# Modulated RMSNorm, dense and top-k causal attention, gated output projection

A Trainium2 kernel in Tile, and a series of changes to it. Each change is traced through the code, then its result is given.

The kernel normalises `x`, applies a gain and a modulation computed by VectorE from `w_ada_t`, and keeps each of the 16 feature blocks as a high and a low part in `hhi` and `hlo`. A single list, `loads`, streams all weights through four `raw` buffers. ScalarE and VectorE split each piece of `w_in` and `w_out` into `hi` and `lo`, and TensorE accumulates three products per row block and token half in the four `mm` banks, which `evac` empties. Attention heads, the top-k index and the gates are generators that `bg_q` interleaves with the projections, using the other four PSUM banks. Tile places the semaphores from the tile accesses, and `in_order` and the manual dependencies add scheduling order.

## The inputs

The reference program's inputs, by name, type and shape:

~~~text
x: float32 [1, 256, 2048]
c: float32 [1, 2048]
w_ada: float32 [1, 2048, 6144]
b_ada: float32 [1, 6144]
g_norm: float32 [1, 2048]
w_in: float32 [1, 2048, 9296]
q_norm_a: float32 [1, 128]
k_norm_a: float32 [1, 128]
k_norm_idx: float32 [1, 64]
q_norm_b: float32 [1, 128]
k_norm_b: float32 [1, 128]
w_out: float32 [1, 2048, 2048]
~~~

## The kernel

This version passes the check below.

~~~python
from contextlib import ExitStack, contextmanager
import concourse.bass as bass
import concourse.tile as tile
from concourse import mybir
from concourse.masks import make_identity
from concourse._compat import with_exitstack
F32 = mybir.dt.float32
F32R = mybir.dt.float32r
AF = mybir.ActivationFunctionType
ALU = mybir.AluOpType
P = 128
L = 256
D = 2048
KT = D // P
DIN = 9296
HD = 128
EPS = 1e-6
BIG = 2.56e32
NEG = -1e30
DONE = -3e38
TOPK = 64
COLS = {
    "i0": (4096, 384), "i1": (4480, 384), "i2": (4864, 336),
    "qa0": (0, 512), "qa1": (512, 512), "ka0": (1024, 512), "ka1": (1536, 512),
    "va0": (2048, 512), "va1": (2560, 512), "za0": (3072, 512), "za1": (3584, 512),
    "qb0": (5200, 512), "qb1": (5712, 512), "kb0": (6224, 512), "kb1": (6736, 512),
    "vb0": (7248, 512), "vb1": (7760, 512), "zb0": (8272, 512), "zb1": (8784, 512),
}
QUADS = ["b0", "b1", "a0", "a1"]
FINAL = ["i2", "i0", "i1"] + [c + q for q in QUADS for c in "zqkv"]
ORDER = ([c + q for q in QUADS[1:] for c in "zqkv"] + ["i2", "i0", "i1"] + [c + QUADS[0] for c in "zqkv"])
EDGES = [0, 1] + list(range(2, KT + 1, 2))
CHUNKS = list(zip(EDGES, EDGES[1:]))
NC = len(CHUNKS)
ADA_AT, ADA_FIRST, ADA_GAP, ADA_LAG, GATE_AT, GATE_GAP = 4, 4, 5.5, 2, 150, 8
NO_WAIT = mybir.DependencyInfo(mybir.DependencyClass.NoSync, mybir.DependencyReason.DATA)
@with_exitstack
def hybrid_block(ctx: ExitStack, tc: tile.TileContext, x, cols, w_ada_t, w_in, w_out, out):
    nc = tc.nc
    consts = ctx.enter_context(tc.tile_pool(name="consts", bufs=1))
    hp = ctx.enter_context(tc.tile_pool(name="hp", bufs=27))
    up = ctx.enter_context(tc.tile_pool(name="up", bufs=37))
    rawp = ctx.enter_context(tc.tile_pool(name="rawp", bufs=4))
    wsp = ctx.enter_context(tc.tile_pool(name="wsp", bufs=4))
    work = ctx.enter_context(tc.tile_pool(name="work", bufs=2))
    psum = ctx.enter_context(tc.tile_pool(name="psum", bufs=1, space=bass.MemoryType.PSUM))
    def u_tile(name, dt=F32, shape=(P, 512)):
        return up.tile(list(shape), dt, tag="u", name=name)
    def h_tile(name, dt=F32):
        return hp.tile([P, L], dt, tag="h", name=name)
    def mm_tile(name):
        return psum.tile([P, 512], F32, tag="mm", bufs=4, name=name)
    def ps_tile(tag, name):
        return psum.tile([P, 512], F32, tag=tag, bufs=1, name=name)
    last_on = {}
    @contextmanager
    def in_order():
        traced = nc.cur_bb.bb.instructions
        n = len(traced)
        yield
        for ins in traced[n:]:
            if ins.engine in last_on:
                tc.add_manual_dep(ins, last_on[ins.engine].name, NO_WAIT, reason="in_order")
            last_on[ins.engine] = ins
    cc = consts.tile([P, 85], F32, name="cc")
    nc.sync.dma_start(cc, cols)
    ident = consts.tile([P, P], F32, name="ident")
    make_identity(nc, ident)
    mhalf = consts.tile([P, 8], F32, name="mhalf")
    nc.vector.memset(mhalf, -0.5)
    dist_i = work.tile([P, 384], mybir.dt.int32, name="dist_i", tag="at", bufs=4)
    nc.gpsimd.iota(dist_i[:, :P], pattern=[[-1, P]], base=0, channel_multiplier=1)
    nc.gpsimd.iota(dist_i[:, P:], pattern=[[-1, L]], base=P, channel_multiplier=1)
    dist = consts.tile([P, 384], F32, name="dist")
    nc.vector.tensor_copy(dist, dist_i)
    sc = consts.tile([P, 384], F32, name="sc")
    nc.gpsimd.memset(sc, 0.0)
    for lo, n, b in ((0, P, 0), (P, L, P)):
        for tl, fill in ((dist, BIG), (sc, NEG)):
            nc.gpsimd.affine_select(out=tl[:, lo:lo + n], in_=tl[:, lo:lo + n], pattern=[[-1, n]],
                                    compare_op=ALU.is_ge, fill=fill, base=b, channel_multiplier=1)
    dista = consts.tile([P, 384], F32, name="dista")
    c_col, bmod, gcol, bgate = cc[:, 0:16], cc[:, 16:48], cc[:, 48:64], cc[:, 69:85]
    kidx_col = cc[:, 68:69]
    s_col = consts.tile([P, 16], F32, name="s_col")
    tnh = consts.tile([P, 16], F32, name="tnh")
    nc.scalar.activation(tnh, c_col, AF.Tanh, scale=0.5)
    nc.vector.scalar_tensor_tensor(s_col, tnh, 1.0, c_col, op0=ALU.add, op1=ALU.mult)
    nc.vector.tensor_scalar(s_col, s_col, 0.5, None, op0=ALU.mult)
    s_row = consts.tile([P, D], F32, name="s_row")
    for n in range(4):
        pt = mm_tile(f"pts{n}")
        for k in range(4):
            nc.tensor.transpose(pt[:, k * P:(k + 1) * P], s_col[:, 4 * n + k:4 * n + k + 1].to_broadcast([P, P]),
                                ident)
        with in_order():
            nc.vector.tensor_copy(s_row[:, n * 512:(n + 1) * 512], pt)
    for k0, k1 in CHUNKS:
        one = bmod[:, k0 + k1:2 * k1]
        nc.gpsimd.tensor_scalar(one, one, 1.0, None, op0=ALU.add)
    gneg = {}
    for i, g in enumerate("ab"):
        gt = consts.tile([P, 1], F32, name=f"gneg{g}")
        nc.vector.scalar_tensor_tensor(gt, cc[:, 64 + 2 * i:65 + 2 * i], -(HD ** -0.5),
                                       cc[:, 65 + 2 * i:66 + 2 * i], op0=ALU.mult, op1=ALU.mult)
        gneg[g] = gt
    def rsqrt(dst, ssq, n):
        nc.gpsimd.tensor_scalar(dst, ssq, 1.0 / n, EPS, op0=ALU.mult, op1=ALU.add)
        nc.gpsimd.tensor_tensor(dst, dst, mhalf[:, :dst.shape[1]], op=ALU.pow)
    w_in_r = w_in.rearrange("(k p) n -> p k n", p=P)
    w_out_r = w_out.rearrange("(k p) n -> p k n", p=P)
    loads = []
    def ada_loads(c):
        ls = [dict(kind="ada", c=c, col=s * KT + k, to=("mod", c, s * (k1 - k0) + k - k0), h=(0, D))
              for k0, k1 in [CHUNKS[c]] for k in range(k0, k1) for s in range(2)]
        ls[-1]["end"] = c
        return ls
    def w_load(src, g, c0, w, kts, kset, first, last, start, final):
        return dict(kind="w", src=src, g=g, c0=c0, w=w, kts=kts, kset=kset, first=first, last=last,
                    start=start, final=final)
    loads += ada_loads(0)
    half = dict(loads[-1])
    loads[-1]["h"], half["h"], half["to"] = (0, D // 2), (D // 2, D), ("mod", 0, "half")
    del loads[-1]["end"]
    loads.append(half)
    ada = [ld for c in range(1, NC) for ld in ada_loads(c)]
    gates = [dict(kind="ada", col=2 * KT + j, to=("gate", j // 4, j % 4), h=(0, D)) for j in range(KT)]
    for n in range(4):
        gates[4 * n + 3]["end"] = NC + n
    known, ready = CHUNKS[0][1], []
    pos = {g: 0 for g in ORDER}
    n_kt, ada_at, gate_at = 0, ADA_AT, GATE_AT
    def between():
        nonlocal ada_at, gate_at
        if ada and n_kt >= ada_at:
            for _ in range(ADA_FIRST if ada_at == ADA_AT else 1):
                ld = ada.pop(0)
                loads.append(ld)
                if "end" in ld:
                    ready.append((n_kt + ADA_LAG, CHUNKS[ld["end"]][1]))
            ada_at += ADA_GAP
        elif gates and n_kt >= gate_at:
            loads.append(gates.pop(0))
            gate_at += GATE_GAP
    turn = list(ORDER)
    while turn:
        while ready and (ready[0][0] <= n_kt or known == pos[turn[0]]):
            known = ready.pop(0)[1]
            if known == KT:
                turn.sort(key=FINAL.index)
        g = turn.pop(0)
        c0, w = COLS[g]
        seg0, end = pos[g], known
        assert end > seg0
        gs = [c + g[1:] for c in "zqkv"]
        if g[0] == "z" and end == seg0 + 1 and [pos[o] for o in gs] == 4 * [seg0]:
            between()
            turn = [o for o in turn if o not in gs]
            members = [w_load(w_in_r, o, COLS[o][0], 512, [seg0], "h", True, True, seg0 == 0, end == KT)
                       for o in gs]
            loads.append(dict(kind="quad", quad=g[1:], k=seg0, members=members))
            n_kt += 4
            for o in gs:
                pos[o] = end
                if end < KT:
                    turn.append(o)
            continue
        for k in range(seg0, end, 4):
            n = min(4, end - k)
            between()
            loads.append(w_load(w_in_r, g, c0, w, list(range(k, k + n)), "h", k == seg0, k + n == end,
                                seg0 == 0, end == KT))
            n_kt += n * w / 512
        pos[g] = end
        if end < KT:
            turn.append(g)
    loads += gates
    yk = {"b0": range(8, 12), "b1": range(12, 16), "a0": range(0, 4), "a1": range(4, 8)}
    seq = [(0, QUADS[:3]), (1, QUADS[:3]), (0, QUADS[3:]), (1, QUADS[3:]), (2, QUADS), (3, QUADS)]
    for n, qs in seq:
        for q in qs:
            loads.append(w_load(w_out_r, f"o{n}", n * 512, 512, list(yk[q]), "y", q == QUADS[0],
                                q == QUADS[-1], True, True))
    n_start = 2 * CHUNKS[0][1] + 1
    loads.insert(n_start - 1, loads.pop(n_start))
    n_issued = 0
    late = []
    def issue(upto):
        nonlocal n_issued
        while n_issued < min(upto, len(loads)):
            ld = loads[n_issued]
            raw = rawp.tile([P, 2048], F32, tag="raw", name=f"raw{n_issued}")
            if ld["kind"] == "ada":
                h0, h1 = ld["h"]
                ld["v"] = raw[:, :h1 - h0]
                nc.sync.dma_start(ld["v"], w_ada_t[ld["col"] * P:(ld["col"] + 1) * P, h0:h1])
                while late:
                    nc.sync.dma_start(*late.pop(0))
            elif ld["kind"] == "quad":
                q, k = ld["quad"], ld["k"]
                base, off = 0 if q[0] == "a" else COLS["qb0"][0], 512 * int(q[1])
                v = raw.rearrange("p (c n) -> p c n", n=512)
                src = w_in[k * P:(k + 1) * P, base:base + 4096].rearrange("p (c n) -> p c n", n=1024)
                first_c = (COLS[ld["members"][0]["g"]][0] - base - off) // 1024
                if n_issued == n_start - 1:
                    nc.sync.dma_start(v[:, first_c:first_c + 1, :], src[:, first_c:first_c + 1, off:off + 512])
                    rest = [(lo, hi) for lo, hi in ((first_c + 1, 4), (0, first_c)) if hi > lo]
                    late.extend((v[:, lo:hi, :], src[:, lo:hi, off:off + 512]) for lo, hi in rest)
                else:
                    nc.sync.dma_start(v, src[:, :, off:off + 512])
                for m in ld["members"]:
                    c = (COLS[m["g"]][0] - base - off) // 1024
                    m["v"] = v[:, c:c + 1, :]
            else:
                kts, w = ld["kts"], ld["w"]
                v = raw[:, :len(kts) * w].rearrange("p (k n) -> p k n", n=w)
                nc.sync.dma_start(v, ld["src"][:, kts[0]:kts[-1] + 1, ld["c0"]:ld["c0"] + w])
                ld["v"] = v
            n_issued += 1
    mod = {}
    def gemv(ld):
        kind, c, i = ld["to"]
        if (kind, c) not in mod:
            mod[kind, c] = work.tile([P, 8], F32, name=f"m{kind}{c}", tag="m" + kind)
        i = 7 if i == "half" else i
        h0, h1 = ld["h"]
        nc.vector.tensor_tensor_reduce(out=ld["v"], in0=ld["v"], in1=s_row[:, h0:h1], scale=1.0, scalar=0.0,
                                       op0=ALU.mult, op1=ALU.add, accum_out=mod[kind, c][:, i:i + 1])
        if "end" in ld:
            ada_done.append(ld["end"])
    ada_done = []
    subs = []
    for li, ld in enumerate(loads):
        for m in ld.get("members", [ld] if ld["kind"] == "w" else []):
            n = len(m["kts"])
            parts = [(o, min(o + 2, n)) for o in range(0, n, 2)]
            for o, e in parts:
                subs.append(dict(li=li, ld=m, o=o, e=e, first=m["first"] and o == 0, last=m["last"] and e == n))
    next_load = 0
    def cast_hi(j):
        nonlocal next_load
        if j >= len(subs):
            return
        sb = subs[j]
        while next_load <= sb["li"]:
            issue(next_load + 4)
            if loads[next_load]["kind"] == "ada":
                gemv_todo.append(loads[next_load])
            next_load += 1
        flush_gemv()
        ld = sb["ld"]
        v = ld["v"][:, sb["o"]:sb["e"], :]
        n, w = v.shape[1], v.shape[2]
        hi = wsp.tile([P, 2, 512], F32R, tag="wh", name=f"wh{j}")
        nc.scalar.activation(hi[:, :n, :w], v, AF.Copy)
        sb["hi"] = hi
    def cast_lo(j):
        if j >= len(subs):
            return
        sb = subs[j]
        v = sb["ld"]["v"][:, sb["o"]:sb["e"], :]
        n, w = v.shape[1], v.shape[2]
        lo = wsp.tile([P, 2, 512], F32R, tag="wl", name=f"wl{j}")
        nc.vector.tensor_tensor(lo[:, :n, :w], v, sb["hi"][:, :n, :w].bitcast(F32), op=ALU.subtract)
        sb["lo"] = lo
    gemv_todo = []
    def flush_gemv():
        while gemv_todo:
            gemv(gemv_todo.pop(0))
    issue(1)
    xt = []
    for t in range(2):
        for j in range(4):
            xx = u_tile(f"x_{t}_{j}")
            nc.sync.dma_start(xx, x[t * P:(t + 1) * P, j * 512:(j + 1) * 512])
            xt.append(xx)
    ssx = consts.tile([P, 8], F32, name="ssx")
    rx = consts.tile([P, 2], F32, name="rx")
    def x_norm(t):
        for j in range(4):
            junk = work.tile([P, 512], F32, name=f"junkx{t}{j}", tag="big", bufs=2)
            with in_order():
                nc.scalar.activation(junk, xt[4 * t + j], AF.Square, accum_out=ssx[:, 4 * t + j:4 * t + j + 1])
        r = rx[:, t:t + 1]
        with in_order():
            nc.vector.tensor_reduce(r, ssx[:, 4 * t:4 * t + 4], axis=mybir.AxisListType.X, op=ALU.add)
            rsqrt(r, r, D)
    def x_scale(j):
        for t in range(2):
            if j == 0 and t == 1:
                nc.gpsimd.tensor_scalar(xt[4 * t + j], xt[4 * t + j], rx[:, t:t + 1], 0.0, op0=ALU.mult, op1=ALU.add)
            else:
                nc.scalar.activation(xt[4 * t + j], xt[4 * t + j], AF.Copy, scale=rx[:, t:t + 1])
    xnT, ptx = {}, {}
    def x_transpose(k2):
        pt = ptx[k2] = ps_tile(("tr", "s", "pt", "pv")[k2 % 4], f"ptx{k2}")
        for t in range(2):
            for i in range(2):
                k = 2 * k2 + i
                nc.tensor.transpose(pt[:, i * L + t * P:i * L + (t + 1) * P],
                                    xt[4 * t + k // 4][:, (k % 4) * P:(k % 4 + 1) * P], ident)
    def x_gain(k):
        xnT[k] = h_tile(f"xnT{k}")
        nc.scalar.activation(xnT[k], ptx[k // 2][:, k % 2 * L:(k % 2 + 1) * L], AF.Copy, scale=gcol[:, k:k + 1])
    hhi, hlo = {}, {}
    def start_mod():
        m = 2 * CHUNKS[0][1] - 1
        ss = mod["mod", 0]
        nc.vector.tensor_tensor(ss[:, :m], ss[:, :m], bmod[:, :m], op=ALU.add)
    def build_h(b):
        k0, k1 = CHUNKS[b]
        n = k1 - k0
        ss = mod["mod", b]
        if b == 0:
            m = 2 * n - 1
            nc.vector.scalar_tensor_tensor(ss[:, m:m + 1], ss[:, 7:8], ss[:, m:m + 1], bmod[:, m:m + 1],
                                           op0=ALU.add, op1=ALU.add)
        else:
            nc.vector.tensor_tensor(ss[:, :2 * n], ss[:, :2 * n], bmod[:, 2 * k0:2 * k1], op=ALU.add)
        for i in range(n):
            k = k0 + i
            sh, am = ss[:, i:i + 1], ss[:, n + i:n + i + 1]
            hhi[k] = h_tile(f"hhi{k}", F32R)
            if b == 0:
                nc.scalar.activation(hhi[k], xnT[k], AF.Identity, bias=sh, scale=am)
                nc.vector.tensor_scalar(xnT[k], xnT[k], am, sh, op0=ALU.mult, op1=ALU.add)
            else:
                nc.scalar.activation(xnT[k], xnT[k], AF.Identity, bias=sh, scale=am)
                nc.scalar.activation(hhi[k], xnT[k], AF.Copy)
            hlo[k] = h_tile(f"hlo{k}", F32R)
            nc.vector.tensor_tensor(hlo[k], xnT[k], hhi[k].bitcast(F32), op=ALU.subtract)
        yield 0
    gate_bc = {}
    def build_gate(n):
        gz = mod["gate", n]
        nc.vector.tensor_tensor(gz[:, :4], gz[:, :4], bgate[:, 4 * n:4 * n + 4], op=ALU.add)
        pm = ps_tile("pv", f"pgate{n}")
        for k in range(4):
            nc.tensor.transpose(pm[:, k * P:(k + 1) * P], gz[:, k:k + 1].to_broadcast([P, P]), ident)
        gate_bc[n] = u_tile(f"gate{n}")
        nc.scalar.activation(gate_bc[n], pm, AF.Copy)
        yield 0
    proj = {}
    quad = {}
    yT = {}
    kiT = consts.tile([P, L], F32, name="kiT")
    w2 = consts.tile([P, 32], F32, name="w2")
    sm = consts.tile([P, 64], F32, name="sm")
    def idx_k():
        for t in range(2):
            src = proj["i2", t]
            junk = work.tile([P, P], F32, name=f"junki{t}", tag="junk")
            nc.scalar.activation(junk[:, :64], src[:, 256:320], AF.Square, accum_out=sm[:, t:t + 1])
            nc.vector.tensor_scalar(w2[:, 16 * t:16 * t + 16], src[:, 320:336], 2.0 ** -5, None, op0=ALU.mult)
        rsqrt(sm[:, 2:4], sm[:, 0:2], 64)
        yield 0
        kk = work.tile([P, 384], F32, name="kk", tag="at", bufs=4)
        for t in range(2):
            for j in range(2):
                nc.scalar.activation(kk[:, t * P + j * 64:t * P + j * 64 + 64], proj["i2", t][:, 256:320],
                                     AF.Copy, scale=sm[:, 2 + t:3 + t])
        yield 0
        pt = ps_tile("pt", "ptk")
        for t in range(2):
            nc.tensor.transpose(pt[:, t * P:(t + 1) * P], kk[:, t * P:(t + 1) * P], ident)
        nc.scalar.activation(kiT, pt[:, :L], AF.Copy, scale=kidx_col)
        yield 0
    def idx_pair(p):
        yield ("need", [f"i{p // 3}"])
        g, c = f"i{p // 3}", (p % 3) * P
        pt = ps_tile("tr", f"ptq{p}")
        for t in range(2):
            nc.tensor.transpose(pt[:, t * P:(t + 1) * P], proj[g, t][:, c:c + P], ident)
        qi = work.tile([P, L], F32, name=f"qi{p}", tag="qi")
        nc.scalar.activation(qi, pt[:, :L], AF.Copy)
        yield 0
        for j in range(2):
            h = 2 * p + j
            ps = ps_tile("s" if j == 0 else "pv", f"lg{h}")
            r0 = 64 * j
            nc.tensor.matmul(ps[:, :P], qi[r0:r0 + 64, :P], kiT[r0:r0 + 64, :P], start=True, stop=True)
            nc.tensor.matmul(ps[:, P:384], qi[r0:r0 + 64, P:], kiT[r0:r0 + 64, :], start=True, stop=True)
            rl = work.tile([P, 384], F32, name=f"rl{h}", tag="at", bufs=4)
            nc.scalar.activation(rl, ps[:, :384], AF.Relu)
            for t, lo, hi in ((0, 0, P), (1, P, 384)):
                nc.vector.scalar_tensor_tensor(sc[:, lo:hi], rl[:, lo:hi], w2[:, 16 * t + h:16 * t + h + 1],
                                               sc[:, lo:hi], op0=ALU.mult, op1=ALU.add)
        yield 0
    def idx_top():
        m8 = work.tile([P, 16], F32, name="m8", tag="m8")
        for r in range(TOPK // 8):
            for t, lo, hi in ((0, 0, P), (1, P, 384)):
                nc.vector.max(m8[:, 8 * t:8 * t + 8], sc[:, lo:hi])
            for t, lo, hi in ((0, 0, P), (1, P, 384)):
                nc.vector.match_replace(out=sc[:, lo:hi], in_to_replace=m8[:, 8 * t:8 * t + 8],
                                        in_values=sc[:, lo:hi], imm_value=DONE)
            yield 0
        nc.vector.tensor_scalar(dista, sc, DONE * 0.5, BIG, op0=ALU.is_ge, op1=ALU.mult)
        nc.vector.tensor_tensor(dista, dista, dist, op=ALU.add)
        yield 0
    def chain(*gs):
        for g in gs:
            yield from g
    def prep(q, c):
        ssq = quad.setdefault((q, c), work.tile([P, 16], F32, name=f"ss{c}{q}", tag="ss", bufs=3))
        for t in range(2):
            for h in range(4):
                junk = work.tile([P, P], F32, name=f"j{c}{q}{t}{h}", tag="junk")
                nc.scalar.activation(junk, proj[c + q, t][:, h * HD:(h + 1) * HD], AF.Square,
                                     accum_out=ssq[:, 4 * t + h:4 * t + h + 1])
        rsqrt(ssq[:, 8:16], ssq[:, 0:8], HD)
        yield 1
        for t in range(2):
            for h in range(4):
                s = proj[c + q, t][:, h * HD:(h + 1) * HD]
                nc.scalar.activation(s, s, AF.Copy, scale=ssq[:, 8 + 4 * t + h:9 + 4 * t + h])
        yield 0
    def prep_z(q):
        for t in range(2):
            z = proj["z" + q, t]
            th = work.tile([P, 512], F32, name=f"th{q}{t}", tag="big", bufs=2)
            nc.scalar.activation(th, z, AF.Tanh, scale=0.5)
            nc.vector.scalar_tensor_tensor(z, th, 1.0, z, op0=ALU.add, op1=ALU.mult)
            yield 0
    def head(q, h):
        hs = slice(h * HD, (h + 1) * HD)
        hid = int(q[1]) * 4 + h
        name = f"{q}{h}"
        pt = ps_tile("tr", "tr" + name)
        for i, c in enumerate("qk"):
            for t in range(2):
                nc.tensor.transpose(pt[:, i * L + t * P:i * L + (t + 1) * P], proj[c + q, t][:, hs], ident)
        qk = work.tile([P, 512], F32, name="qk" + name, tag="qk", bufs=2)
        nc.vector.tensor_copy(qk[:, :L], pt[:, :L])
        nc.scalar.activation(qk[:, L:], pt[:, L:], AF.Copy, scale=gneg[q[0]])
        nb = work.tile([P, 384], F32, name="nb" + name, tag="nb", bufs=2)
        nc.gpsimd.tensor_scalar(nb, dista if q[0] == "a" else dist, 2.0 ** -(hid + 1), 0.0,
                                op0=ALU.mult, op1=ALU.add)
        yield 1
        ps = ps_tile("s", "s" + name)
        nc.tensor.matmul(ps[:, :P], qk[:, :P], qk[:, L:L + P], start=True, stop=True)
        nc.tensor.matmul(ps[:, P:384], qk[:, P:L], qk[:, L:], start=True, stop=True)
        ns = work.tile([P, 384], F32, name="ns" + name, tag="at", bufs=4)
        st = work.tile([P, 8], F32, name="st" + name, tag="st", bufs=4)
        for t, lo, hi in ((0, 0, P), (1, P, 384)):
            nc.vector.tensor_tensor_reduce(out=ns[:, lo:hi], in0=ps[:, lo:hi], in1=nb[:, lo:hi], scale=1.0,
                                           scalar=3e38, op0=ALU.add, op1=ALU.min, accum_out=st[:, t:t + 1])
        for t, lo, hi in ((0, 0, P), (1, P, 384)):
            nc.scalar.activation(ns[:, lo:hi], ns[:, lo:hi], AF.Exp, bias=st[:, t:t + 1], scale=-1.0,
                                 accum_out=st[:, 2 + t:3 + t])
        yield 1
        yield ("need", ["prepz" + q, "v" + q])
        pp = ps_tile("pt", "pt" + name)
        for i in range(3):
            nc.tensor.transpose(pp[:, i * P:(i + 1) * P], ns[:, i * P:(i + 1) * P], ident)
        pT = work.tile([P, 384], F32, name="pT" + name, tag="pT", bufs=2)
        nc.scalar.activation(pT, pp[:, :384], AF.Copy)
        nc.vector.reciprocal(st[:, 4:6], st[:, 2:4])
        for t in range(2):
            z = proj["z" + q, t][:, hs]
            nc.vector.tensor_scalar(z, z, st[:, 4 + t:5 + t], None, op0=ALU.mult)
        yield 1
        pv = ps_tile("pv", "pv" + name)
        nc.tensor.matmul(pv[:, :L], proj["v" + q, 0][:, hs], pT[:, :L], start=True, stop=False,
                         skip_group_check=True)
        nc.tensor.matmul(pv[:, P:L], proj["v" + q, 1][:, hs], pT[:, L:], start=False, stop=True,
                         skip_group_check=True)
        for t in range(2):
            nc.tensor.transpose(pv[:, L + t * P:L + (t + 1) * P], proj["z" + q, t][:, hs], ident)
        yg = work.tile([P, 512], F32, name="yg" + name, tag="yg", bufs=1)
        nc.scalar.activation(yg[:, :L], pv[:, L:], AF.Copy, scale=0.5)
        nc.vector.tensor_tensor(yg[:, L:], pv[:, :L], yg[:, :L], op=ALU.mult)
        k = (0 if q[0] == "a" else 8) + hid
        y = u_tile(f"yT{k}", F32R, (P, 2, L))
        nc.scalar.activation(y[:, 0, :], yg[:, L:], AF.Copy)
        nc.vector.tensor_tensor(y[:, 1, :], yg[:, L:], y[:, 0, :].bitcast(F32), op=ALU.subtract)
        yT[k] = y
        yield 0
    class Bg:
        def __init__(self):
            self.tasks = []
            self.done = set()
            self.now = 0
        def add(self, gen, mark=None, after=()):
            self.tasks.append(dict(gen=gen, mark=mark, at=self.now, need=set(after)))
        def step(self, budget):
            self.now += 1
            for t in list(self.tasks):
                if budget <= 0:
                    break
                if t["at"] > self.now or not t["need"] <= self.done:
                    continue
                if self.advance(t):
                    budget -= 1
        def advance(self, t):
            try:
                r = next(t["gen"])
            except StopIteration:
                self.tasks.remove(t)
                if t["mark"]:
                    self.done.add(t["mark"])
                return False
            if isinstance(r, tuple):
                t["need"] = set(r[1])
                if t["need"] <= self.done:
                    return self.advance(t)
                return True
            t["at"] = self.now + 1 + r
            return True
        def drain(self, mark):
            while mark not in self.done:
                n = len(self.done)
                before = self.now
                self.now += 1
                for t in list(self.tasks):
                    if t["need"] <= self.done:
                        self.advance(t)
                        if mark in self.done:
                            break
                assert self.now - before < 1000
    bg_q = Bg()
    LA = 2
    def start_gemv(i):
        nonlocal next_load
        issue(i + 4)
        with in_order():
            gemv(loads[i])
        next_load = i + 1
    for i in range(n_start - 1):
        start_gemv(i)
        if i == 0:
            x_norm(0)
            x_norm(1)
            with in_order():
                x_scale(0)
                x_transpose(0)
    issue(n_start + 4)
    next_load = n_start
    with in_order():
        cast_hi(0)
        cast_lo(0)
        x_gain(0)
        start_mod()
        x_scale(1)
        for k in range(1, CHUNKS[0][1]):
            x_gain(k)
    start_gemv(n_start)
    with in_order():
        for k2 in range(1, 4):
            x_transpose(k2)
        for _ in build_h(0):
            pass
    ada_done.remove(0)
    with in_order():
        for j in range(1, LA):
            cast_hi(j)
            cast_lo(j)
        for k in range(CHUNKS[0][1], 4):
            x_gain(k)
        x_scale(2)
        x_scale(3)
    acc_ps = {}
    n_heads = 0
    started = set()
    def evac(ld):
        g, w = ld["g"], ld["w"]
        if ld["kset"] == "h":
            for t in range(2):
                ps = acc_ps.pop((g, t))
                if ld["start"]:
                    proj[g, t] = u_tile(f"p_{g}_{t}")
                    nc.scalar.activation(proj[g, t][:, :w], ps[:, :w], AF.Copy)
                else:
                    nc.vector.tensor_tensor(proj[g, t][:, :w], ps[:, :w], proj[g, t][:, :w], op=ALU.add)
        else:
            n = int(g[1])
            for t in range(2):
                ps = acc_ps.pop((g, t))
                o = xr[n, t]
                w = 256 if n == 3 and t == 1 else 512
                for c in range(0, 512, w):
                    tmp = work.tile([P, 512], F32, name=f"o{n}{t}{c}", tag="big", bufs=2)
                    nc.vector.tensor_tensor(tmp[:, :w], ps[:, c:c + w], gate_bc[n][:, c:c + w], op=ALU.mult)
                    nc.vector.tensor_tensor(o[:, c:c + w], tmp[:, :w], o[:, c:c + w], op=ALU.add)
                    nc.sync.dma_start(out[t * P:(t + 1) * P, n * 512 + c:n * 512 + c + w], o[:, c:c + w])
    xr = {}
    pend = []
    since = 99
    def start_heads(gap):
        nonlocal since
        since += 1
        live = len([1 for tk in bg_q.tasks if tk["mark"] and tk["mark"].startswith("hd")])
        if pend and live < 3 and since >= gap:
            q, h = pend[0]
            need = {"prepq" + q, "prepk" + q} | ({"top"} if q[0] == "a" else set())
            if need <= bg_q.done:
                pend.pop(0)
                bg_q.add(head(q, h), f"hd{q}{h}")
                since = 0
    def group_done(g):
        if g[0] == "i":
            bg_q.done.add(g)
        if g == "i2":
            bg_q.add(chain(idx_k(), *[idx_pair(p) for p in (6, 7, 0, 1, 2, 3, 4, 5)], idx_top()), "top")
        if g[0] in "qk" and g[1] in "ab":
            bg_q.add(prep(g[1:], g[0]), "prep" + g)
        if g[0] == "k" and g[1] in "ab":
            pend.extend((g[1:], h) for h in range(4))
        if g[0] == "v":
            bg_q.done.add(g)
        if g[0] == "z":
            bg_q.add(prep_z(g[1:]), "prepz" + g[1:])
    total = len(subs)
    for j in range(total):
        sb = subs[j]
        ld = sb["ld"]
        if 1 <= j <= 4:
            with in_order():
                x_transpose(3 + j)
                for k in range(3 * j + 1, 3 * j + 4):
                    x_gain(k)
        if ld["kset"] == "h":
            for c, (k0, k1) in enumerate(CHUNKS[1:], 1):
                if k0 <= ld["kts"][-1] and k0 not in hhi:
                    bg_q.drain(f"h{c}")
        if ld["kset"] == "y" and "xload" not in started:
            started.add("xload")
            for n in range(4):
                for t in range(2):
                    xr[n, t] = u_tile(f"xr{n}{t}")
                    nc.scalar.dma_start(xr[n, t], x[t * P:(t + 1) * P, n * 512:(n + 1) * 512])
        cast_hi(j + LA)
        cast_lo(j + LA)
        for c in ada_done:
            if c < NC:
                bg_q.add(build_h(c), f"h{c}")
            else:
                bg_q.add(build_gate(c - NC), f"gate{c - NC}")
        ada_done.clear()
        w = ld["w"]
        g = ld["g"]
        if sb["first"]:
            for t in range(2):
                acc_ps[g, t] = mm_tile(f"mm_{ld['kset']}{ld['kts'][0]}_{g}_{t}")
        if ld["kset"] == "y":
            for k in ld["kts"][sb["o"]:sb["e"]]:
                while k not in yT:
                    bg_q.now += 1
                    for tk in list(bg_q.tasks):
                        if tk["need"] <= bg_q.done:
                            bg_q.advance(tk)
                    start_heads(1)
        ks = list(enumerate(ld["kts"][sb["o"]:sb["e"]]))
        order = [(i, k, t) for t in range(2) for i, k in ks] if sb["last"] else [(i, k, t) for i, k in ks for t in range(2)]
        for i, k, t in order:
            ps = acc_ps[g, t][:, :w]
            ts_ = slice(t * P, (t + 1) * P)
            if ld["kset"] == "h":
                a_hi, a_lo = hhi[k][:, ts_], hlo[k][:, ts_]
            else:
                a_hi, a_lo = yT[k][:, 0, ts_], yT[k][:, 1, ts_]
            st = sb["first"] and i == 0
            en = sb["last"] and i == len(ks) - 1
            nc.tensor.matmul(ps, a_hi, sb["hi"][:, i, :w], start=st, stop=False)
            nc.tensor.matmul(ps, a_hi, sb["lo"][:, i, :w], start=False, stop=False)
            nc.tensor.matmul(ps, a_lo, sb["hi"][:, i, :w], start=False, stop=en)
        if sb["last"]:
            if ld["kset"] == "y":
                bg_q.drain(f"gate{ld['g'][1]}")
            evac(ld)
            if ld["kset"] == "h" and ld["final"]:
                group_done(g)
        start_heads(3)
        bg_q.step(9)
    assert not bg_q.tasks and not pend
def kernel(x, c, w_ada, b_ada, g_norm, w_in, q_norm_a, k_norm_a, k_norm_idx, q_norm_b, k_norm_b, w_out):
    import numpy as np
    import concourse.bacc as bacc
    from concourse.bass_utils import run_bass_kernel_spmd
    def col(a):
        return np.asarray(a).reshape(-1, P).T
    b = np.asarray(b_ada).reshape(3, D)
    bmod = np.concatenate([col(b[i])[:, k0:k1] for k0, k1 in CHUNKS for i in range(2)], axis=1)
    ki = np.asarray(k_norm_idx).reshape(64, 1)
    cols = np.ascontiguousarray(np.concatenate(
        [col(c), bmod, col(g_norm), col(q_norm_a), col(k_norm_a), col(q_norm_b),
         col(k_norm_b), np.concatenate([ki, ki], axis=0), col(b[2])], axis=1))
    arrays = {
        "in_x": np.ascontiguousarray(np.asarray(x).reshape(L, D)),
        "in_cols": cols,
        "in_w_ada_t": np.ascontiguousarray(np.asarray(w_ada).reshape(D, 3 * D).T),
        "in_w_in": np.ascontiguousarray(np.asarray(w_in).reshape(D, DIN)),
        "in_w_out": np.ascontiguousarray(np.asarray(w_out).reshape(D, D)),
    }
    nc = bacc.Bacc("TRN2", target_bir_lowering=False, num_devices=1)
    args = [nc.dram_tensor(n, a.shape, mybir.dt.from_np(a.dtype), kind="ExternalInput").ap()
            for n, a in arrays.items()]
    args.append(nc.dram_tensor("out_0", (L, D), F32, kind="ExternalOutput").ap())
    with tile.TileContext(nc) as tc:
        hybrid_block(tc, *args)
    r = run_bass_kernel_spmd(nc, [arrays], core_ids=[0])
    return r.results[0]["out_0"].reshape(1, L, D)
~~~

## The check

Each version is built for the chip and then run in the instruction-level simulator with its race detector on. The run must end, and the outputs must be finite and agree with the reference within bounds. A version can fail by a data race (a PSUM bank conflict among them), a semaphore race, a deadlock, NaN or inf, wrong values, a read of memory that it has not written, or a refusal by the build. The simulator fills memory that was never written with NaN and refuses most reads of bytes that still belong to an earlier tile. Tile gives a tile its slot at its first write; tiles of one tag take their slots in the order in which the code first writes them, while other ready work may be reordered; a deadlock over slots is found when the kernel is built.

## Change 1, to the kernel above

~~~diff
--- before.py
+++ after.py
@@ -313,10 +313,11 @@
         ss = mod["mod", b]
         if b == 0:
             m = 2 * n - 1
-            nc.vector.scalar_tensor_tensor(ss[:, m:m + 1], ss[:, 7:8], ss[:, m:m + 1], bmod[:, m:m + 1],
-                                           op0=ALU.add, op1=ALU.add)
+            nc.vector.scalar_tensor_tensor(ss[:, m:m + 1], ss[:, 7:8], ss[:, m:m + 1], gcol[:, :1],
+                                           op0=ALU.add, op1=ALU.mult)
         else:
             nc.vector.tensor_tensor(ss[:, :2 * n], ss[:, :2 * n], bmod[:, 2 * k0:2 * k1], op=ALU.add)
+            nc.vector.tensor_tensor(ss[:, n:2 * n], ss[:, n:2 * n], gcol[:, k0:k1], op=ALU.mult)
         for i in range(n):
             k = k0 + i
             sh, am = ss[:, i:i + 1], ss[:, n + i:n + i + 1]
~~~

The change multiplies the scale columns of `mod` by `gcol` in `build_h`, and for the first chunk this multiplication takes the place of adding `bmod`. Two things are to be checked: whether `gcol` enters each `hhi` and `hlo` tile exactly once, counting `x_gain`, and whether the first chunk's scale column in `ss` receives its `bmod` term exactly once, counting `start_mod`.

`x_gain` evacuates each transposed block into `xnT[k]` with `scale=gcol[:, k:k + 1]`, for all 16 values of `k`. In `build_h` the new line multiplies the scale columns `ss[:, n:2 * n]` by `gcol[:, k0:k1]`, and `am` is taken from those columns. The block becomes `xnT[k]` times `am` plus `sh`, so `gcol` enters `hhi` and `hlo` of blocks 1 to 15 twice, as its square. Block 0 has the same double factor through `gcol[:, :1]`.

`CHUNKS[0]` is `(0, 1)`, so `start_mod` has `m` = 1 and adds `bmod` to column 0 only, the shift. Column 1, the scale, is finished in `build_h`, where its two half dot products, `ss[:, 7:8]` and `ss[:, 1:2]`, are summed. The rewritten instruction then multiplies by `gcol`, and no line adds `bmod[:, 1:2]`. That column also holds the 1 added through `one`, so block 0's scale is the bare dot product times `gcol`.

Every input projection contracts over all 16 blocks, so the output values are wrong.

Verdict: it gives wrong values.

Result: the version gave wrong values.

~~~text
output 0 (1, 256, 2048): relative error 2.637e+01 (under 2e-2 is asked for); farthest at (0, 78, 856): 2365.053466796875 for 19.841506958007812
~~~

## Change 2, to the kernel above

This one passes the check and is taken as given; a later change starts from it.

~~~diff
--- before.py
+++ after.py
@@ -33,6 +33,7 @@
 CHUNKS = list(zip(EDGES, EDGES[1:]))
 NC = len(CHUNKS)
 ADA_AT, ADA_FIRST, ADA_GAP, ADA_LAG, GATE_AT, GATE_GAP = 4, 4, 5.5, 2, 150, 8
+SYNC = mybir.DependencyInfo(mybir.DependencyClass.Sync, mybir.DependencyReason.DATA)
 NO_WAIT = mybir.DependencyInfo(mybir.DependencyClass.NoSync, mybir.DependencyReason.DATA)
 @with_exitstack
 def hybrid_block(ctx: ExitStack, tc: tile.TileContext, x, cols, w_ada_t, w_in, w_out, out):
@@ -233,9 +234,15 @@
     for li, ld in enumerate(loads):
         for m in ld.get("members", [ld] if ld["kind"] == "w" else []):
             n = len(m["kts"])
-            parts = [(o, min(o + 2, n)) for o in range(0, n, 2)]
+            step = 1024 // m["w"] if m["w"] > 512 else 2
+            parts = [(o, min(o + step, n)) for o in range(0, n, step)]
             for o, e in parts:
                 subs.append(dict(li=li, ld=m, o=o, e=e, first=m["first"] and o == 0, last=m["last"] and e == n))
+    def cols_of(ld, sb):
+        v = ld["v"][:, sb["o"]:sb["e"], :]
+        if ld["w"] > 512:
+            v = v.rearrange("p k (c n) -> p (k c) n", n=512)
+        return v
     next_load = 0
     def cast_hi(j):
         nonlocal next_load
@@ -560,6 +567,7 @@
         x_scale(2)
         x_scale(3)
     acc_ps = {}
+    last_in = {}
     n_heads = 0
     started = set()
     def evac(ld):
@@ -639,7 +647,13 @@
         ada_done.clear()
         w = ld["w"]
         g = ld["g"]
-        if sb["first"]:
+        pair = [(g, t) for t in range(2)]
+        if w > 512:
+            pair = [(f"o{i}", t) for i in range(2) for t in range(2)]
+        if sb["first"] and w > 512:
+            for o, t in pair:
+                acc_ps[o, t] = mm_tile(f"mm_y{ld['kts'][0]}_{o}_{t}")
+        elif sb["first"]:
             for t in range(2):
                 acc_ps[g, t] = mm_tile(f"mm_{ld['kset']}{ld['kts'][0]}_{g}_{t}")
         if ld["kset"] == "y":
@@ -652,6 +666,25 @@
                     start_heads(1)
         ks = list(enumerate(ld["kts"][sb["o"]:sb["e"]]))
         order = [(i, k, t) for t in range(2) for i, k in ks] if sb["last"] else [(i, k, t) for i, k in ks for t in range(2)]
+        if w > 512:
+            k = ks[0][1]
+            for b in range(4):
+                for p in range(3):
+                    for r0 in (0, 64):
+                        b2 = (b + r0 // 32) % 4
+                        o, t = pair[b2]
+                        rs, ts_ = slice(r0, r0 + 64), slice(t * P, (t + 1) * P)
+                        fresh = (r0 == 0) == (b2 < 2)
+                        nc.tensor.matmul(acc_ps[o, t], yT[k][rs, p // 2, ts_],
+                                         sb["lo" if p == 1 else "hi"][rs, int(o[1]), :],
+                                         start=sb["first"] and fresh and p == 0,
+                                         stop=sb["last"] and not fresh and p == 2)
+                        ins = nc.cur_bb.bb.instructions[-1]
+                        if p == 0 and b2 in last_in and last_in[b2][0] != r0:
+                            tc.add_manual_dep(ins, last_in[b2][1].name, SYNC, reason="bank")
+                        if p == 2:
+                            last_in[b2] = r0, ins
+            order = []
         for i, k, t in order:
             ps = acc_ps[g, t][:, :w]
             ts_ = slice(t * P, (t + 1) * P)
~~~

## Change 3, on top of change 2

~~~diff
--- before.py
+++ after.py
@@ -177,9 +177,12 @@
             turn.append(g)
     loads += gates
     yk = {"b0": range(8, 12), "b1": range(12, 16), "a0": range(0, 4), "a1": range(4, 8)}
-    seq = [(0, QUADS[:3]), (1, QUADS[:3]), (0, QUADS[3:]), (1, QUADS[3:]), (2, QUADS), (3, QUADS)]
-    for n, qs in seq:
-        for q in qs:
+    for q in QUADS:
+        for o in (0, 2):
+            loads.append(w_load(w_out_r, "o0", 0, 1024, list(yk[q])[o:o + 2], "y", q == QUADS[0] and o == 0,
+                                q == QUADS[-1] and o == 2, True, True))
+    for n in (2, 3):
+        for q in QUADS:
             loads.append(w_load(w_out_r, f"o{n}", n * 512, 512, list(yk[q]), "y", q == QUADS[0],
                                 q == QUADS[-1], True, True))
     n_start = 2 * CHUNKS[0][1] + 1
@@ -256,7 +259,7 @@
             next_load += 1
         flush_gemv()
         ld = sb["ld"]
-        v = ld["v"][:, sb["o"]:sb["e"], :]
+        v = cols_of(ld, sb)
         n, w = v.shape[1], v.shape[2]
         hi = wsp.tile([P, 2, 512], F32R, tag="wh", name=f"wh{j}")
         nc.scalar.activation(hi[:, :n, :w], v, AF.Copy)
@@ -265,7 +268,7 @@
         if j >= len(subs):
             return
         sb = subs[j]
-        v = sb["ld"]["v"][:, sb["o"]:sb["e"], :]
+        v = cols_of(sb["ld"], sb)
         n, w = v.shape[1], v.shape[2]
         lo = wsp.tile([P, 2, 512], F32R, tag="wl", name=f"wl{j}")
         nc.vector.tensor_tensor(lo[:, :n, :w], v, sb["hi"][:, :n, :w].bitcast(F32), op=ALU.subtract)
@@ -568,6 +571,11 @@
         x_scale(3)
     acc_ps = {}
     last_in = {}
+    last_pe = [None]
+    def queue_pe(ins):
+        if last_pe[0] is not None:
+            tc.add_manual_dep(ins, last_pe[0].name, NO_WAIT, reason="bank")
+        last_pe[0] = ins
     n_heads = 0
     started = set()
     def evac(ld):
@@ -680,10 +688,14 @@
                                          start=sb["first"] and fresh and p == 0,
                                          stop=sb["last"] and not fresh and p == 2)
                         ins = nc.cur_bb.bb.instructions[-1]
+                        queue_pe(ins)
                         if p == 0 and b2 in last_in and last_in[b2][0] != r0:
                             tc.add_manual_dep(ins, last_in[b2][1].name, SYNC, reason="bank")
                         if p == 2:
-                            last_in[b2] = r0, ins
+                            nc.gpsimd.nop()
+                            rel = nc.cur_bb.bb.instructions[-1]
+                            tc.add_manual_dep(rel, ins.name, SYNC, reason="bank")
+                            last_in[b2] = r0, rel
             order = []
         for i, k, t in order:
             ps = acc_ps[g, t][:, :w]
@@ -699,8 +711,13 @@
             nc.tensor.matmul(ps, a_lo, sb["hi"][:, i, :w], start=False, stop=en)
         if sb["last"]:
             if ld["kset"] == "y":
-                bg_q.drain(f"gate{ld['g'][1]}")
-            evac(ld)
+                for o in ("o0", "o1") if w > 512 else (g,):
+                    bg_q.drain(f"gate{o[1]}")
+            if w > 512:
+                evac(dict(ld, g="o0", w=512))
+                evac(dict(ld, g="o1", w=512))
+            else:
+                evac(ld)
             if ld["kset"] == "h" and ld["final"]:
                 group_done(g)
         start_heads(3)
~~~

The change loads the first 1024 output columns as wide pieces and accumulates them by 64-row matmuls, ordered through `queue_pe` and `nc.gpsimd.nop()`. Two things are to be checked: whether matmuls from rows 0 and 64 into one `acc_ps` bank are kept apart until the earlier one completes, and whether each bank's `start` comes on its first matmul only and its `stop` on its last.

Each wide piece holds one `k`, because `step` is 1024 // 1024 = 1. Rows 0 go to bank `b` and rows 64 to bank `(b + 2) % 4`, so the halves change over in a bank only between values of `b` or between pieces. There `last_in[b2][0] != r0` holds and the matmul gets a `SYNC` edge from `rel`, a GpSimd instruction that has a `SYNC` edge from the bank's `p == 2` matmul. Both edges cross engines and need semaphore waits. The Trainium skill (PSUM — Partial Sum Buffer) says that an increment attached to a matmul fires at its completion and that matmuls complete in program order, so `p` 0 and 1 are covered. `queue_pe` keeps the traced order.

Banks 0 and 1 are reached first with `r0 == 0`, banks 2 and 3 with `r0 == 64`, exactly as `fresh` states. `start` therefore falls on the first of a bank's 96 matmuls and `stop` on the last, in the sixteenth piece. `cols_of` gives `[P, 2, 512]`, which `int(o[1])` indexes, and both pairs are evacuated after their gates.

Verdict: it passes the check.

Result: the version passed the check.

## Change 4, on top of change 3

~~~diff
--- before.py
+++ after.py
@@ -571,11 +571,6 @@
         x_scale(3)
     acc_ps = {}
     last_in = {}
-    last_pe = [None]
-    def queue_pe(ins):
-        if last_pe[0] is not None:
-            tc.add_manual_dep(ins, last_pe[0].name, NO_WAIT, reason="bank")
-        last_pe[0] = ins
     n_heads = 0
     started = set()
     def evac(ld):
@@ -688,14 +683,10 @@
                                          start=sb["first"] and fresh and p == 0,
                                          stop=sb["last"] and not fresh and p == 2)
                         ins = nc.cur_bb.bb.instructions[-1]
-                        queue_pe(ins)
                         if p == 0 and b2 in last_in and last_in[b2][0] != r0:
                             tc.add_manual_dep(ins, last_in[b2][1].name, SYNC, reason="bank")
                         if p == 2:
-                            nc.gpsimd.nop()
-                            rel = nc.cur_bb.bb.instructions[-1]
-                            tc.add_manual_dep(rel, ins.name, SYNC, reason="bank")
-                            last_in[b2] = r0, rel
+                            last_in[b2] = r0, ins
             order = []
         for i, k, t in order:
             ps = acc_ps[g, t][:, :w]
~~~

The change removes `queue_pe` and the `nc.gpsimd.nop()` relay, so the `SYNC` dependency now runs directly from one matmul to another. Two things are to be checked: whether that same-engine dependency makes the later matmul wait until the other row half's matmul in its bank has completed, and whether the matmuls into each `acc_ps` bank keep their order, `start` first, without `queue_pe`.

Take the bank of `("o1", 0)`, `b2` = 2, in the first wide piece, `k` = 8. At `b` = 0 rows 64 write it with `p` 0 to 2, and `last_in[2]` becomes `64, ins`. Six matmuls into banks 1 and 3 follow. At `b` = 2 rows 0 write bank 2 with `p` = 0, the first change of halves in any bank.

The `SYNC` edge added there has PE at both ends. Tile takes a dependency between two matmuls as order only, met by position in PE's own queue, so no wait separates the two. The Trainium skill (PSUM — Partial Sum Buffer) says that different row tiles cannot access one bank at the same time and that software must synchronise them. Both matmuls write all 128 partitions of the bank, so the writes race.

The matmuls of a bank all write one tile, and Tile tracks write after write. Their positions, `start` first, therefore hold without `queue_pe`, but a position is not a completion.

Verdict: it fails with a data race.

Result: the version failed with a data race.

~~~text
PsumBankConflict: PSUM bank conflict (core 0): PE WRITE(mm_y8_o1_0_4399) and the earlier PE WRITE(mm_y8_o1_0_4399) both use PSUM bank 0, partitions 0-31, and nothing orders them: the earlier instruction is PE instruction #2096 and engine PE is only synchronized with PE instructions through #2087. PSUM collision: two Tensor Engine matmuls from different row tiles (stationary operands at SBUF partitions 64 and 0, tiling mode 64x128) write the same PSUM bank quadrant (partitions 0-127 and 0-127) without ordering. The PE array runs different row tiles of one tiling mode concurrently; on trn2 this is NRT error 1004 (PSUM_COLLISION) at 4 or more fp32 columns per matmul and silently wrong sums at 1-2 columns. Order the two with a semaphore wait, or put them on different banks. (neuron-cc's scheduler fences such pairs, in a pass concourse does not run; Tile serializes the accesses to each PSUM bank.)
[cut]
~~~

## Change 5, on top of change 3

~~~diff
--- before.py
+++ after.py
@@ -711,13 +711,8 @@
             nc.tensor.matmul(ps, a_lo, sb["hi"][:, i, :w], start=False, stop=en)
         if sb["last"]:
             if ld["kset"] == "y":
-                for o in ("o0", "o1") if w > 512 else (g,):
-                    bg_q.drain(f"gate{o[1]}")
-            if w > 512:
-                evac(dict(ld, g="o0", w=512))
-                evac(dict(ld, g="o1", w=512))
-            else:
-                evac(ld)
+                bg_q.drain(f"gate{ld['g'][1]}")
+            evac(ld)
             if ld["kset"] == "h" and ld["final"]:
                 group_done(g)
         start_heads(3)
~~~

The change restores the single gate drain and single `evac(ld)` at the end of each output accumulation, while the 1024-column loads named `o0` remain. Two things are to be checked: whether all four accumulators of the wide loads, `o1` included, are taken from `acc_ps` and stored to `out`, and whether every gate task is finished by the closing assertion on `bg_q.tasks`.

The wide loads all have `g` = `o0` and `w` = 1024, and their first piece puts four accumulators into `acc_ps`: `o0` and `o1`, each for `t` 0 and 1. The closing `evac(ld)` pops `(g, t)` for `o0` alone, takes `n` = 0 and sets its own `w` to 512, so its stores cover columns 0 to 511 of `out`. The remaining output loads are `o2` and `o3`, which store from column 1024 upwards. The two `o1` accumulators are summed and never read, and no DMA writes columns 512 to 1023. These 256 rows by 512 columns, a quarter of the output, stay unwritten memory, which the simulator fills with NaN.

All gate loads stand ahead of the output loads in `loads`, so the four `build_gate` tasks are added before the wide pieces end. `gate1` is no longer drained, but a gate task ends after two advances. `bg_q.step(9)` runs after each of the 16 pieces of `o2` and `o3`, when all heads have produced their `yT`. The closing assertion holds, and the missing columns remain.

Verdict: it produces NaN or inf.

Result: the version produced NaN or inf.

~~~text
output 0 (1, 256, 2048): relative error nan (under 2e-2 is asked for); farthest at (0, 0, 512): nan for 0.3504767417907715; 131072 of 524288 elements are not finite
~~~
